# A change to a kernel

A Trainium2 kernel in raw Bass. Each change is traced through the code before it is run; then its result is given, and at the end why.

## The inputs

From the reference program:

~~~python
D_MODEL = 2048
BATCH = 1
SEQ = 256
DEPTH = 2
CHUNK = 64
Q_BLOCK = 128
EPS = 1e-6
M_HEADS = 4
M_DQK = 128
M_DV = 256
F_HEADS = 8
F_DH = 128
G_HEADS = 4
G_DK = 256
G_DV = 512
G_RANK = 16
G_TAU = 16.0
D_FF = 5632
CONV_W = 3
N_EVEN = (DEPTH + 1) // 2
N_ODD = DEPTH // 2
EVEN_SIZES = (M_HEADS * M_DQK, M_HEADS * M_DQK, M_HEADS * M_DV, M_HEADS * M_DV, 2 * M_HEADS,
              F_HEADS * F_DH, F_HEADS * F_DH, F_HEADS * F_DH, F_HEADS)
EVEN_IN = sum(EVEN_SIZES)
EVEN_OUT = M_HEADS * M_DV + F_HEADS * F_DH
ODD_SIZES = (G_HEADS * G_DK, G_HEADS * G_DK, G_HEADS * G_DV, G_HEADS * G_DV, G_RANK)
ODD_IN = sum(ODD_SIZES)
ODD_OUT = G_HEADS * G_DV
kernel_name = "hybrid_mlstm_fox_gla_convffn_block"
_drawn_inputs = setup_inputs
def setup_inputs(seed: int = 0) -> dict:
    key = jax.random.key(seed)
    ks = jax.random.split(key, 24)
    nrm = jax.random.normal
    d = D_MODEL
    x = nrm(ks[0], (BATCH, SEQ, d), jnp.float32)
    c = nrm(ks[1], (BATCH, d), jnp.float32)
    ada_w = nrm(ks[2], (DEPTH, d, 6 * d), jnp.float32) * (0.5 * d ** -0.5)
    ada_b = 0.02 * nrm(ks[3], (DEPTH, 6 * d), jnp.float32)
    norm_w = 1.0 + 0.05 * nrm(ks[4], (DEPTH, 4, d), jnp.float32)
    even_in_w = nrm(ks[5], (N_EVEN, d, EVEN_IN), jnp.float32) * d ** -0.5
    i_b = 0.1 * nrm(ks[6], (N_EVEN, M_HEADS), jnp.float32)
    f_b = jnp.linspace(3.0, 6.0, M_HEADS)[None, :] + 0.1 * nrm(ks[7], (N_EVEN, M_HEADS), jnp.float32)
    m_gate_b = jnp.concatenate([i_b, f_b], axis=-1)
    m_norm_w = 1.0 + 0.05 * nrm(ks[8], (N_EVEN, M_HEADS * M_DV), jnp.float32)
    fox_f_b = jnp.linspace(1.0, 4.0, F_HEADS)[None, :] + 0.1 * nrm(ks[9], (N_EVEN, F_HEADS), jnp.float32)
    even_out_w = nrm(ks[10], (N_EVEN, EVEN_OUT, d), jnp.float32) * EVEN_OUT ** -0.5
    odd_in_w = nrm(ks[11], (N_ODD, d, ODD_IN), jnp.float32) * d ** -0.5
    gla_a_w2 = nrm(ks[12], (N_ODD, G_RANK, G_HEADS * G_DK), jnp.float32) * G_RANK ** -0.5
    gla_a_b = 0.1 * nrm(ks[13], (N_ODD, G_HEADS * G_DK), jnp.float32)
    gla_norm_w = 1.0 + 0.05 * nrm(ks[14], (N_ODD, G_HEADS * G_DV), jnp.float32)
    odd_out_w = nrm(ks[15], (N_ODD, ODD_OUT, d), jnp.float32) * ODD_OUT ** -0.5
    ffn_in_w = nrm(ks[16], (DEPTH, d, 2 * D_FF), jnp.float32) * d ** -0.5
    ffn_conv_w = nrm(ks[17], (DEPTH, CONV_W, 1, 2 * D_FF), jnp.float32) * CONV_W ** -0.5
    ffn_conv_b = 0.02 * nrm(ks[18], (DEPTH, 2 * D_FF), jnp.float32)
    ffn_out_w = nrm(ks[19], (DEPTH, D_FF, d), jnp.float32) * D_FF ** -0.5
    return {"x": x, "c": c, "ada_w": ada_w, "ada_b": ada_b, "norm_w": norm_w,
            "even_in_w": even_in_w, "m_gate_b": m_gate_b, "m_norm_w": m_norm_w,
            "fox_f_b": fox_f_b, "even_out_w": even_out_w, "odd_in_w": odd_in_w,
            "gla_a_w2": gla_a_w2, "gla_a_b": gla_a_b, "gla_norm_w": gla_norm_w,
            "odd_out_w": odd_out_w, "ffn_in_w": ffn_in_w, "ffn_conv_w": ffn_conv_w,
            "ffn_conv_b": ffn_conv_b, "ffn_out_w": ffn_out_w}
def setup_inputs(seed=0):
    import zlib
    import numpy as np
    out = dict(_drawn_inputs(seed))
    spreads = {}
    factors = {'m_norm_w': 4.709, 'gla_a_b': 3.974, 'gla_norm_w': 3.87, 'ffn_conv_b': 3.638}
    for name, (base, spread) in spreads.items():
        noise = np.random.default_rng([zlib.crc32(name.encode()), seed]).standard_normal(out[name].shape)
        drawn = base * np.exp(spread * noise) if base else spread * noise
        out[name] = jnp.asarray(drawn.astype(out[name].dtype))
    for name, factor in factors.items():
        out[name] = (out[name] * factor).astype(out[name].dtype)
    return out
~~~

## The kernel

This version passes the check below. Parts that the changes do not touch are left out, as marked.

~~~python
from contextlib import ExitStack
import numpy as np
import concourse.bass as bass
from concourse import mybir
F32 = mybir.dt.float32
F32R = mybir.dt.float32r
U8 = mybir.dt.uint8
ALU = mybir.AluOpType
ACT = mybir.ActivationFunctionType
AX_X = mybir.AxisListType.X
P = 128
T = 256
# ... lines 13 to 21 left out
CONV_W = 3
GATES = 16
UNIT = DK * P
# ... lines 25 to 31 left out
FF_GROUPS = (16, 16, 12)
LEVELS = 8
NEG = -1e30
class Phase:
    def __init__(self, kind, layer, bodies, units, ada, group=0, dest=0, side=None, side0=0):
        self.kind, self.layer, self.bodies, self.units, self.ada = kind, layer, bodies, units, ada
        self.group, self.dest, self.side, self.side0 = group, dest, side, side0
        self.per_body = sum(ada)
        self.k_units = len(range(0, FF_GROUPS[group], 4)) if kind == "ff_down" else 4
        self.tokens = kind in ("values", "mixed", "ff_down")
        self.tiles = units // self.k_units if self.tokens else units
        self.sums = kind == "mixed" or (kind == "ff_down" and group == len(FF_GROUPS) - 1)
        self.norms = (kind == "gates" and layer == 1) or (kind == "ff_up" and group == 0)
        self.peel = self.head = 0
    def place(self, n, t, a, pairs):
        self.n0, self.t0, self.a0, self.pairs = n, t, a, pairs
        self.end = n + self.bodies * self.units
        self.a_end = a + self.bodies * self.per_body
        self.closes = self.per_body > 0 and self.a_end % PIECES == 0
        pairs += 2 * self.bodies if self.kind == "ff_up" else 0
        return self.end, t + self.bodies * self.tiles, self.a_end, pairs
# ... lines 53 to 63 left out
def plan():
    no, down = (0,) * 4, (1, 2, 2, 1) * 4
    phases = [Phase("gates", 0, 1, 1, (0,)),
              Phase("values", 0, 1, 8, (2,) * 8, dest=M_HEADS * M_DV),
              Phase("columns", 0, 2, 4, (3,) * 4, dest=MQ, side="fox"),
              Phase("values", 0, 1, 8, (3, 2) * 4, side="fox", side0=2),
              Phase("columns", 0, 2, 4, (2,) * 4, dest=MO, side="mlstm"),
              Phase("mixed", 0, 1, 16, (0, 0, 0, 1, 1, 2, 2, 2, 2, 2, 2, 2, 2, 2, 0, 0)),
              Phase("ff_up", 0, 8, 4, (1,) * 4, 0), Phase("ff_down", 0, 1, 16, down, 0),
              Phase("ff_up", 0, 8, 4, (1,) * 4, 1), Phase("ff_down", 0, 1, 16, down, 1),
              Phase("ff_up", 0, 6, 4, (1,) * 4, 2),
              Phase("ff_down", 0, 1, 12, (1, 2, 2, 1, 2, 2, 1, 2, 2, 1, 0, 0), 2),
              Phase("gates", 1, 1, 1, (0,)),
              Phase("columns", 1, 4, 4, (2,) * 4, dest=GQ, side="decay"),
              Phase("values", 1, 2, 8, (0,) * 8, side="gla"),
              Phase("columns", 1, 2, 8, (0,) * 8, dest=GR, side="gla", side0=2),
              Phase("mixed", 1, 1, 16, (0, 0, 0, 0, 0, 1, 1, 1, 1, 1, 1, 1, 1, 0, 0, 0)),
              Phase("ff_up", 1, 8, 4, (1,) * 4, 0), Phase("ff_down", 1, 1, 16, no * 4, 0),
              Phase("ff_up", 1, 8, 4, no, 1), Phase("ff_down", 1, 1, 16, no * 4, 1),
              Phase("ff_up", 1, 6, 4, no, 2), Phase("ff_down", 1, 1, 12, no * 3, 2)]
    state = (0, 0, 2 * PIECES, 0)
    for ph in phases:
        state = ph.place(*state)
        starts_gla = ph.side == "gla" and ph.side0 == 0
        ph.head = int(starts_gla or ph.sums or ph.norms or ph.kind in ("ff_up", "ff_down"))
        if ph.side == "mlstm" or (ph.side == "gla" and ph.kind == "columns"):
# ... lines 90 to 95 left out
PHASES, UNITS = plan()
X_PIECES = ((0, 0, 1024), (0, 1024, 1024), (1, 0, 1024), (1, 1024, 512), (1, 1536, 512))
S_Y, S_X = 16, 24
S_R, S_RHO, S_EPS, S_WARM = 64, 66, 68, 69
CHUNKS = D // 512
PAUSE = next(ph for ph in PHASES if ph.side == "gla").a0
EARLY_END = next(ph for ph in PHASES if ph.side == "mlstm").a0
assert (EARLY_END - 2 * PIECES) % EARLY_SLOTS == 0
def piece_slot(ph, k):
    a = ph.a0 - 2 * PIECES + k
    if ph.a0 < EARLY_END:
        assert ph.bodies == 1 or ph.per_body % EARLY_SLOTS == 0
        return a % EARLY_SLOTS, a // EARLY_SLOTS, ph.per_body // EARLY_SLOTS
    early = EARLY_END - 2 * PIECES
    return ((a - early) % ADA_SLOTS, early // EARLY_SLOTS + (a - early) // ADA_SLOTS, ph.per_body // ADA_SLOTS)
V_ADAB = 0
V_NORM = V_ADAB + SECTIONS * DK
V_MNORM = V_NORM + LAYERS * 4 * DK
V_GNORM = V_MNORM + M_HEADS * M_DV // P
V_AB = V_GNORM + G_HEADS * G_DV // P
V_GATEB = V_AB + G_HEADS * G_DK // P
V_COEF = V_GATEB + 1
V_CONV = V_COEF + M_HEADS + F_HEADS
FF_TILES = 2 * D_FF // P
# ... lines 120 to 126 stand in the diff
        self.sem, self.base, self.at, self.extra = sem, start, start, 0
    def tick(self, k=1):
        self.at = self.at + k
        self.extra += k
        return k
    def step(self, k=1):
        self.tick(k)
        return self.at
    def enter(self, i, per):
        self.base, self.per, self.extra = self.at, per, 0
        self.at = self.at + i * per
    def leave(self, trips):
        assert self.extra == self.per, (self.extra, self.per)
        self.at = self.base + trips * self.per
def repeat(eng, ph, body):
    at = 0
    while at < ph.bodies:
        stop = at
        while stop < ph.bodies and not ph.straight(stop):
            stop += 1
        ph.now = at
        if stop - at > 1:
            with eng.Fori(at, stop) as i:
                body(i)
# ... lines 151 to 156 left out
def program(nc, w_dram, head_dram, ada_dram, c_dram, vec_dram, x_dram, ident_dram, causal_dram, blocks_dram, w2_dram, row_dram,
            out_dram):
    with ExitStack() as ctx:
# ... lines 160 to 168 left out
        region = sb("region", [P, REGION])
        mid = nc.alloc_sbuf_tensor_at("mid", [P, 16, 2 * T], F32R, offset=region_at)
        x = sb("x", [P, TB, D])
        y = sb("y", [P, DK, T])
        act = sb("act", [P, DK, 2 * T], F32R)
        raw = sb("raw", [P, RAW_SLOTS, UNIT])
        hi = sb("hi", [P, SPLIT_SLOTS, UNIT], F32R)
        lo = sb("lo", [P, SPLIT_SLOTS, UNIT], F32R)
        piece = sb("piece", [P, ADA_SLOTS, PIECE])
        cond = sb("cond", [P, D])
        part = sb("part", [P, 2 * PIECES])
        vec = sb("vec", [P, V_END])
        mod = sb("mod", [P, SECTIONS, DK])
        alpha = sb("alpha", [P, DK])
        gamma = sb("gamma", [P, DK])
        ident = sb("ident", [P, P])
        ones = sb("ones", [P, T])
        causal = sb("causal", [P, TB, T])
        blocks = sb("blocks", [P, LEVELS, P], U8)
        gates = sb("gates", [GATES, T])
        extra = sb("extra", [P, 4 * T])
        stat = sb("stat", [P, 72])
        yf = flat(y[:, :, :])
        yt = split2(yf)
# ... lines 193 to 198 stand in the diff
        gamma_rows = region[0:DK, V_AT + 7 * T:V_AT + 7 * T + P]
        gamma_row = region[:, V_AT + 8 * T:V_AT + 16 * T]
        pieces = [piece[:, 0, :], piece[:, 1, :], yf[:, 0:PIECE], yf[:, PIECE:2 * PIECE]]
        gate_t1 = region[0:GATES, MO * T:(MO + 1) * T]
        gate_t2 = region[0:GATES, (MO + 1) * T:(MO + 2) * T]
        gate_rows = extra[0:GATES, 0:T]
        def row(k):
            return extra[0:GATES, (1 + k) * T:(2 + k) * T]
        def fox_part(k, a, b):
            return region[:, (MO + 4 * k + a) * T:(MO + 4 * k + b) * T]
        def fox_q(k):
            return fox_part(k, 0, 1)
        def fox_v(k):
            return split2(fox_part(k, 1, 2))
        def fox_l(k):
            return split2(fox_part(k, 2, 4))
        def m_part(k, a, b):
            return region[:, (FQ + 5 * k + a) * T:(FQ + 5 * k + b) * T]
        def m_q(k):
            return m_part(k, 0, 1)
        def m_v(k):
            return split2(m_part(k, 1, 3))
        def m_l(k):
            return split2(m_part(k, 3, 5))
        pf = flat(piece[:, :, :])
        g_q, g_k, g_a, g_r = (pf[:, k * 2 * T:(k + 1) * 2 * T] for k in range(4))
        g_e = extra[:, 0:2 * T]
        g_s = split2(extra[:, 2 * T:4 * T])
        g_w2 = extra[0:G_RANK, :]
# ... lines 228 to 231 left out
        def g_decay(h):
            return region[:, bass.ds((GR + 8 + 2 * h) * T, 2 * T)]
        def halves(ap, b, right):
            return ap.rearrange("p (n two c) -> p n two c", two=2, c=b)[:, :, right, :]
        bank = [ctx.enter_context(nc.psum_tensor(f"bank{k}", [P, 512], F32)) for k in range(8)]
# ... lines 237 to 239 left out
        s_unit = sem("unit_done")
        s_evac = sem("tile_evacuated")
# ... lines 242 to 246 left out
        s_in = {k: sem(f"loaded_{k}") for k in ("c", "vec", "x", "ident", "causal", "blocks")}
# ... lines 248 to 250 left out
        s_v = sem("vector_step")
# ... lines 252 to 300 left out
        def unit(ph, i, j):
            return ph.n0 + i * ph.units + j
        def fox_pair(ph, i, j):
            return ph.side0 + (i if ph.units == 4 else j // 4), j % 4
        @block.sync
        def _(sp):
# ... lines 307 to 309 left out
            def load_unit(n, slot):
                src = w_dram[bass.ds(n, 1)].rearrange("a p n -> p (a n)")
                sp.dma_start(raw[:, slot, :], src).then_inc(s_raw[slot], 16)
            def load_piece(a, slot):
                src = ada_dram[bass.ds(a, 1)].rearrange("a p n -> p (a n)")
                sp.dma_start(pieces[slot], src).then_inc(s_piece[slot], 16)
            for kt in range(DK):
                for k in range(4):
# ... lines 318 to 321 left out
                    sp.dma_start(region[:, slot * PIECE:(slot + 1) * PIECE], src).then_inc(s_head[slot], 16)
                if kt == 0:
                    sp.dma_start(vec[:, :], vec_dram).then_inc(s_in["vec"], 16)
# ... lines 325 to 338 left out
            sp.dma_start(extra[:, :], blocks_dram).then_inc(s_in["blocks"], 16)
            for ph in PHASES:
                def body(i, ph=ph):
                    k = 0
                    for j in range(ph.units):
# ... lines 344 to 365 left out
                if ph.kind == "gates" and ph.layer == 1:
# ... lines 367 to 377 left out
        def _(sc):
# ... lines 379 to 382 left out
            def split_next(ph, i, j):
# ... lines 384 to 386 left out
                split(unit(ph, i, j) + 1, m % SPLIT_SLOTS, m % RAW_SLOTS,
                      HEAD_USES + m // RAW_SLOTS + i * (ph.units // RAW_SLOTS) + 1)
# ... lines 389 to 406 left out
            def pre_norm(ph):
                q = 2 * ph.layer + int(ph.kind == "ff_up")
                sh = 6 * ph.layer + 3 * int(ph.kind == "ff_up")
# ... lines 410 to 432 left out
            def square_y(ph, chunk):
                m = 2 * ph.layer + int(ph.kind == "ff_down")
                for tb in range(TB):
                    if tb == 0:
                        sc.wait_ge(s_yt, CHUNKS * m + chunk + 1)
                    else:
                        sc.wait_ge(s_evac, 2 + ph.t0 + chunk + 1)
# ... lines 440 to 455 left out
            def gate_ln():
                sc.wait_ge(s_evac, 2 + 1)
                sc.activation(gate_t1, gates[:, :], ACT.Abs).then_inc(s["gate_abs_exp"], 1)
# ... lines 459 to 462 left out
            def u_tile(k):
                return region[:, bass.ds(k * T, T)]
            def column(c):
                return stat[:, c:c + 1]
            def before_split(ph, i, j):
                if ph.side == "fox":
# ... lines 469 to 475 left out
                if ph.side == "mlstm" and j == 0:
# ... lines 477 to 481 left out
                if ph.side == "gla" and j == 0:
# ... lines 483 to 488 left out
                    sc.activation(g_q, region[:, bass.ds(GQ * T + h * 2 * T, 2 * T)], ACT.Copy)
                    sc.activation(g_k, region[:, bass.ds(GK * T + h * 2 * T, 2 * T)], ACT.Copy)
# ... lines 491 to 503 left out
            def after_split(ph, i, j):
                if ph.side == "fox":
# ... lines 506 to 519 left out
                if ph.side == "mlstm":
                    for k in range(2):
                        done = 2 * i + k + 1
                        if j == 1:
                            sc.wait_ge(s["mlstm_max_ready"], done)
                            for tb in range(TB):
                                sc.activation(column(8 * k + 4 + tb),
                                              stat[:, bass.ds(32 + tb * GATES + M_HEADS + 2 * i + k, 1)], ACT.Exp,
# ... lines 528 to 544 left out
                if ph.side == "decay":
                    if j == 1:
# ... lines 547 to 549 left out
                        for dh in range(2):
                            z_ps, bias = bank[4][:, dh * T:(dh + 1) * T], vec[:, bass.ds(V_AB + 2 * i + dh, 1)]
                            sc.activation(region[:, bass.ds((GR + 8 + 2 * i + dh) * T, T)], z_ps, ACT.Identity,
# ... lines 553 to 582 left out
            def gate_function(ph, c):
                _, gated, gate0, func = tail(ph)
                sc.wait_ge(s_evac, 2 + ph.t0 - (0 if c == gated[-1] else 4))
                at_ = region[:, (gate0 + 4 * c) * T:(gate0 + 4 * c + 4) * T]
# ... lines 587 to 619 left out
            def head():
# ... lines 621 to 639 left out
                for b in range(0, 8, 2):
                    at = (FQ + 2 * b) * T
                    sc.activation(region[:, at:at + 2 * T], bank[b][:, :], ACT.Copy).then_inc(s_hea, 1)
            head()
            def gelu(ph, q, slot):
                sc.wait_ge(s_evac, 2 + ph.t0 + 2 * q + 2)
                sc.wait_ge(s_mul, ph.pairs + q + 1)
                sc.activation(gelu_g[:, slot, :], conv_g[:, slot, :], ACT.Gelu_apprx_tanh).then_inc(s_gelu, 1)
            def to_mid(ph, q, slot):
                sc.wait_ge(s_mul, ph.pairs + q + 3)
                sc.activation(flat(mid[:, bass.ds(q, 1), 0:T]), ff_m[:, slot, :], ACT.Copy).then_inc(s_mh, 1)
            for ph in PHASES:
                if ph.norms:
                    q = 2 * ph.layer + int(ph.kind == "ff_up")
# ... lines 654 to 656 left out
                if ph.kind == "values" and ph.layer == 0 and ph.side is None:
# ... lines 658 to 660 left out
                def body(i, ph=ph):
                    for j in range(ph.units):
# ... lines 663 to 669 left out
                        if ph.kind == "ff_up" and not (first_body(i) and j < 2):
# ... lines 671 to 676 left out
                        if ph.sums:
                            if ph.kind == "ff_down" and j == 1:
                                sc.activation(stat[:, S_WARM:S_WARM + 1], stat[:, S_EPS:S_EPS + 1], ACT.Sqrt)
                            if j > 0 and ph.token_unit(j - 1)[3]:
                                square_y(ph, ph.tiles * i + ph.token_unit(j - 1)[0])
                            elif j == 0 and i > 0:
                                square_y(ph, ph.tiles * i - 1)
                if ph.kind == "ff_up" and ph.group > 0:
# ... lines 685 to 691 left out
        def _(gp):
# ... lines 693 to 695 left out
            for ph in PHASES:
                if ph is PHASES[0]:
                    gp.wait_ge(s_in["blocks"], 16)
                    gp.tensor_copy(blocks[:, :, :].rearrange("p l t -> p (l t)"), extra[:, :])\
                      .then_inc(s["masks_ready"], 1)
                if ph.kind == "values" and ph.layer == 0 and ph.side is None:
                    gp.wait_ge(s_evac, 2 + ph.t0 + ph.tiles)
                    gp.wait_ge(s["gate_columns_ready"], 1)
                    with gp.Fori(0, F_HEADS // 2) as i:
                        gp.wait_ge(s["fox_attended"], 2 * (i + 1))
                        for k in range(2):
                            gp.tensor_copy(fox_v(k), values[:, :, bass.ds(M_HEADS * M_DV + 2 * P * i + P * k, P)])\
                              .then_inc(s["fox_values_staged"], 1)
                if ph.side == "mlstm":
                    gp.wait_ge(s_evac, 2 + ph.t0)
                    gp.wait_ge(s["fox_stored"], 2 + F_HEADS)
                    with gp.Fori(0, M_HEADS // 2) as i:
                        gp.wait_ge(s["mlstm_squares_summed"], 2 * (i + 1))
                        for k in range(2):
                            gp.tensor_copy(m_v(k), values[:, :, bass.ds(512 * i + 256 * k, 256)])\
                              .then_inc(s["mlstm_values_staged"], 1)
                if ph.side == "gla" and ph.side0 == 0:
                    def stage_values(h, ph=ph):
                        gp.wait_ge(s_evac, 2 + ph.t0 + h + 1)
                        if not first_body(h):
                            gp.wait_ge(s["gla_squares_summed"], h)
                        gp.tensor_copy(g_v, values[:, :, bass.ds(h * G_DV, G_DV)]).then_inc(s["gla_values_staged"], 1)
# ... lines 723 to 725 left out
                if ph.kind == "ff_up":
                    def body(i, ph=ph):
                        for slot in range(2):
                            p = ph.pairs + 2 * i + slot + 1
                            at_ = bass.ds(2 * i + slot, 1)
# ... lines 731 to 738 left out
        def _(ve):
            own = Tally(s_v)
            roots = Tally(s_root)
            def mine():
                ve.wait_ge(s_v, own.at)
# ... lines 744 to 752 left out
            def summed(src, half, at_):
                return ve.scalar_tensor_tensor(out=src, in0=src, scalar=1.0, in1=cond[:, half * PIECE:(half + 1) * PIECE],
                                               op0=ALU.mult, op1=ALU.mult, accum_out=part[:, bass.ds(at_, 1)])
            def close_section(sec):
                two = part[:, sec % 2 * PIECES:(sec % 2 + 1) * PIECES].rearrange("p (k two) -> p k two", two=2)
                ve.wait_ge(s_mac, (sec + 1) * PIECES)
                ve.tensor_tensor(mod[:, sec, :], two[:, :, 0], two[:, :, 1], ALU.add).then_inc(s_pair, 1)
                ve.wait_ge(s_pair, sec + 1)
                ve.tensor_tensor(mod[:, sec, :], mod[:, sec, :], vec[:, V_ADAB + sec * DK:V_ADAB + (sec + 1) * DK],
                                 ALU.add).then_inc(s_mod, 1)
            def rstd(dst, src, width):
                mean(dst, src, width)
                rooted(dst)
            def mean(dst, src, width):
                ve.tensor_scalar(dst, src, 1.0 / width, EPS, ALU.mult, ALU.add).then_inc(s_mean, 1)
            def rooted(dst):
                ve.wait_ge(s_root, roots.step())
                ve.reciprocal(dst, dst).then_inc(s_v, own.tick())
                mine()
            def norm_weight(layer, part):
# ... lines 773 to 775 left out
                ve.scalar_tensor_tensor(out=alpha[:, :], in0=mod[:, scl, :], scalar=1.0, in1=vec[:, w:w + DK],
                                        op0=ALU.add, op1=ALU.mult).then_inc(s_alpha, 1)
            def x_sum(q, tb):
                ve.wait_ge(s_xsq, len(X_PIECES) * q + (2, 5)[tb])
                ve.tensor_reduce(stat[:, S_RHO + tb:S_RHO + tb + 1], stat[:, S_X + 3 * tb:S_X + 3 * tb + 3], AX_X,
                                 ALU.add).then_inc(s_mean, 1)
# ... lines 782 to 785 left out
            def pre_norm(ph):
                q = 2 * ph.layer + int(ph.kind == "ff_up")
                sh = 6 * ph.layer + 3 * int(ph.kind == "ff_up")
                def scaled(p):
                    ve.wait_ge(s_tp, 8 * (q - 1) + p + 1)
                    for kt in (2 * p, 2 * p + 1):
                        i_ = ve.tensor_scalar(y[:, kt, :], bank[4 + p % 4][:, (kt % 2) * T:(kt % 2 + 1) * T],
                                              alpha[:, kt:kt + 1], mod[:, sh, kt:kt + 1], ALU.mult, ALU.add)
# ... lines 794 to 809 left out
            def gate_weight(layer, part):
                w = V_NORM + (4 * layer + 2 * part + 1) * DK
                ve.wait_ge(s_mod, 6 * layer + 3 * part + 3)
                ve.tensor_tensor(gamma[:, :], mod[:, 6 * layer + 3 * part + 2, :], vec[:, w:w + DK],
# ... lines 814 to 827 left out
            def post_norm(ph, between):
# ... lines 829 to 833 left out
                ve.tensor_reduce(r, split2(stat[:, S_Y:S_Y + TB * CHUNKS]), AX_X, ALU.add).then_inc(s_mean, 1)
# ... lines 835 to 838 left out
                for k, (tb, at, size) in enumerate(X_PIECES):
# ... lines 840 to 842 left out
                    ve.scalar_tensor_tensor(out=x_at, in0=yt[:, tb, at:at + size], scalar=r[:, tb:tb + 1], in1=x_at,
                                            op0=ALU.mult, op1=ALU.add).then_inc(s_x, 1)
# ... lines 845 to 848 left out
            def gate_rows_ready():
                ve.wait_ge(s["gate_log_ready"], 1)
                ve.scalar_tensor_tensor(out=gate_t2, in0=gates[:, :], scalar=0.0, in1=gate_t1, op0=ALU.min,
                                        op1=ALU.subtract).then_inc(s_v, own.tick())
                mine()
                ve.wait_ge(s["masks_ready"], 1)
                ve.tensor_tensor_scan(gate_rows, ones[0:GATES, :], gate_t2, 0.0, ALU.mult, ALU.add)\
                  .then_inc(s_v, own.tick())
                mine()
                ve.tensor_copy(gate_rows[0:M_HEADS, :], gates[0:M_HEADS, :]).then_inc(s["gate_rows_ready"], 1)
            def row_of(k, head):
                ve.wait_ge(s["gate_rows_ready"], 1)
                return ve.tensor_scalar(row(k), gate_rows, vec[0:GATES, bass.ds(V_COEF + head, 1)], None, ALU.mult)
            def before_split(ph, i, j):
                if ph.side == "fox":
# ... lines 864 to 867 left out
                if ph.side == "mlstm" and j == 0:
# ... lines 869 to 883 left out
            def normed(l_, at_):
                ve.reciprocal(stat[:, at_:at_ + 2], stat[:, at_:at_ + 2]).then_inc(s_v, own.tick())
                mine()
# ... lines 887 to 889 left out
            def masked_max(l_, bank_, at_):
                ve.tensor_tensor(l_, split2(bank_[:, :]), causal[:, :, :], ALU.add).then_inc(s_v, own.tick())
                mine()
                ve.tensor_reduce(stat[:, at_:at_ + 2], l_, AX_X, ALU.max).then_inc(s_v, own.tick())
                mine()
            def grow(h, lv):
# ... lines 896 to 898 left out
                ve.tensor_tensor(halves(g_r, c, 0), halves(g_r, c, 0),
                                 halves(g_a, c, 1)[:, :, c - 1:c].broadcast_to(of), ALU.add)\
                  .then_inc(s_v, own.tick())
                mine()
                ve.tensor_tensor(halves(g_a, c, 1), halves(g_a, c, 1),
                                 halves(g_a, c, 0)[:, :, c - 1:c].broadcast_to(of), ALU.add)\
                                   .then_inc(s["gla_level_exponents"], 1)
            def scale(h, lv):
# ... lines 907 to 909 left out
                ve.tensor_tensor(halves(g_q, b, 1), halves(region[:, bass.ds(GQ * T + h * 2 * T, 2 * T)], b, 1),
                                 g_e[:, 0:T].rearrange("p (n c) -> p n c", c=b), ALU.mult)
                ve.tensor_tensor(halves(g_k, b, 0), halves(region[:, bass.ds(GK * T + h * 2 * T, 2 * T)], b, 0),
# ... lines 913 to 922 left out
            def after_split(ph, i, j):
                if ph.side == "fox":
# ... lines 925 to 936 left out
                if ph.side == "mlstm" and j == 1:
# ... lines 938 to 942 left out
                    for k in range(2):
                        ve.wait_ge(s["mlstm_exp_ready"], 2 * i + k + 1)
                        for tb in range(TB):
                            i_ = ve.tensor_tensor_reduce(m_l(k)[:, tb, :], m_l(k)[:, tb, :],
                                                         bank[5 + 2 * k][:, tb * T:(tb + 1) * T], 1.0, 0.0, ALU.mult,
                                                         ALU.add, stat[:, 8 * k + 2 + tb:8 * k + 3 + tb])
                        i_.then_inc(s_v, own.tick())
                        mine()
                        den = stat[:, 8 * k + 2:8 * k + 4]
                        ve.scalar_tensor_tensor(out=den, in0=den, scalar=-1.0, in1=den, op0=ALU.mult, op1=ALU.max)\
                          .then_inc(s_v, own.tick())
                        mine()
                        ve.tensor_tensor(den, den, stat[:, 8 * k + 4:8 * k + 6], ALU.max).then_inc(s_v, own.tick())
                        mine()
                        normed(m_l(k), 8 * k + 2).then_inc(s["mlstm_weights_ready"], 1)
                if ph.side == "gla":
                    h = ph.side0 + i
                    if j == 0:
                        if not first_body(h):
                            ve.wait_ge(s["gla_attended"], h)
                        ve.memset(g_s[:, :, :], 0.0).then_inc(s_v, own.tick())
                        mine()
# ... lines 965 to 971 left out
            def gla_mean(heads):
                ve.wait_ge(s["gla_squares_summed"], heads)
                ve.tensor_scalar(g_rstd, bank[5][:, T:2 * T], 1.0 / (G_DV * G_DK), EPS, ALU.mult, ALU.add)\
                  .then_inc(s["gla_mean_ready"], 1)
            def gla_normed(heads):
# ... lines 977 to 979 left out
                for dv in range(4):
                    t = 4 * (heads - 1) + dv
                    i_ = ve.scalar_tensor_tensor(out=flat(y[:, bass.ds(t, 1), :]),
                                                 in0=bank[6 + dv // 2][:, (dv % 2) * T:(dv % 2 + 1) * T],
                                                 scalar=vec[:, bass.ds(V_GNORM + t, 1)], in1=g_rstd,
# ... lines 985 to 989 left out
            def mlstm_normed(i, k):
                rooted(m_q(k))
                for dv in range(2):
                    t = 4 * i + 2 * k + dv
                    i_ = ve.scalar_tensor_tensor(out=flat(y[:, bass.ds(t, 1), :]),
                                                 in0=bank[5 + 2 * k][:, dv * T:(dv + 1) * T],
                                                 scalar=vec[:, bass.ds(V_MNORM + t, 1)], in1=m_q(k),
                                                 op0=ALU.mult, op1=ALU.mult)
                i_.then_inc(s["mlstm_stored"], 1)
            def after_evac(ph, i, j):
                if ph.side == "fox":
                    pair, r = fox_pair(ph, i, j)
                    if r == 3:
                        for k in range(2):
                            ve.wait_ge(s["fox_attended"], 2 + 2 * pair + k + 1)
                            ve.tensor_copy(flat(y[:, bass.ds(8 + 2 * pair + k, 1), :]), bank[4 + k][:, 0:T])\
                              .then_inc(s["fox_stored"], 1)
                if ph.side == "mlstm" and j == 3 and i == 0:
# ... lines 1008 to 1016 left out
            def gate(ph, c):
# ... lines 1018 to 1020 left out
                ve.tensor_tensor(four, four, split2(region[:, (gate0 + 4 * c) * T:(gate0 + 4 * c + 4) * T], 4),
# ... lines 1022 to 1064 left out
            ve.memset(stat[:, S_EPS:S_EPS + 1], EPS).then_inc(s_v, own.tick())
            mine()
            ve.sem_inc(s_lo, RAW_SLOTS)
            ve.sem_inc(s_evac, 2)
# ... lines 1069 to 1072 left out
            def head_modulation(kt):
                ve.wait_ge(s_mac, 4 * kt + 4)
                for sec in (1, 0):
                    two = part[:, sec * PIECES + 2 * kt:sec * PIECES + 2 * kt + 2]
                    i_ = ve.scalar_tensor_tensor(out=mod[:, sec, kt:kt + 1], in0=two[:, 0:1], scalar=two[:, 1:2],
                                                 in1=vec[:, V_ADAB + sec * DK + kt:V_ADAB + sec * DK + kt + 1],
                                                 op0=ALU.add, op1=ALU.add)
                i_.then_inc(s_v, own.tick())
                mine()
                ve.scalar_tensor_tensor(out=alpha[:, kt:kt + 1], in0=mod[:, 1, kt:kt + 1], scalar=1.0,
                                        in1=vec[:, V_NORM + kt:V_NORM + kt + 1], op0=ALU.add,
# ... lines 1084 to 1088 left out
            def head():
# ... lines 1090 to 1094 left out
                for kt in range(DK):
                    for k in range(4):
# ... lines 1097 to 1099 left out
                        summed(region[:, slot * PIECE:(slot + 1) * PIECE], k % 2, sec * PIECES + 2 * kt + k % 2)\
                          .then_inc(s_mac, 1)
                    if kt == 0:
                        ve.wait_ge(s_in["vec"], 16)
# ... lines 1104 to 1113 left out
                for b in range(1, 8, 2):
                    at = (FQ + 2 * b) * T
                    ve.tensor_copy(region[:, at:at + 2 * T], bank[b][:, :]).then_inc(s_hev, 1)
            head()
            for ph in PHASES:
# ... lines 1119 to 1121 left out
                if ph.kind == "values" and ph.layer == 0 and ph.side is None:
                    gate_rows_ready()
                if ph.side == "fox" and ph.side0 == 0:
# ... lines 1125 to 1132 left out
                def body(i, ph=ph, late_gamma=late_gamma):
                    k = 0
                    def sum_piece(k):
                        a = ph.a0 + i * ph.per_body + k
                        first = isinstance(a, int) and a % PIECES == 0
                        if first and (k > 0 or ph.side == "mlstm" or not first_body(i)):
                            close_section(a // PIECES - 1)
                        slot, use, per_body = piece_slot(ph, k)
                        ve.wait_ge(s_piece[slot], 16 * (use + i * per_body + 1))
                        start_ = (ph.a0 + ph.now * ph.per_body + k) % (2 * PIECES) - ph.now * ph.per_body
                        summed(pieces[slot], k % 2, start_ + i * ph.per_body).then_inc(s_mac, 1)
                    for j in range(ph.units):
                        before_split(ph, i, j)
                        if not (ph.norms and first_body(i) and j == 0):
                            split_next(ph, i, j)
                        after_split(ph, i, j)
                        if ph.kind == "mixed" and first_body(i):
                            gate_work(ph, j)
                            if j == 0:
                                gate_weight(ph.layer, 0)
                        if ph.sums:
                            if j == (2 if ph.kind == "mixed" else 3):
                                gamma_to_rows(ph)
                            if j in late_gamma:
                                by_gamma(ph, late_gamma.index(j))
                        if ph.kind == "columns" and ph.side == "gla" and i == ph.bodies - 1 and j == ph.units - 1:
                            mixer = PHASES[PHASES.index(ph) + 1]
                            gate(mixer, 0)
                            gate(mixer, 1)
                        if ph.ada[j] > 0:
                            sum_piece(k)
                        n = unit(ph, i, j)
# ... lines 1165 to 1170 stand in the diff
                            at_ = bass.ds(ph.dest + (i * ph.tiles + tile) * 512, 512)
                            for tb in range(TB):
                                tok_ps = bank[2 * (tile_no % 2) + tb][:, :]
                                if ph.kind == "values":
                                    i_ = ve.tensor_copy(values[:, tb, at_], tok_ps)
                                elif ph.kind == "ff_down" and ph.group > 0:
                                    i_ = ve.tensor_tensor(yt[:, tb, at_], yt[:, tb, at_], tok_ps, ALU.add)
                                else:
                                    i_ = ve.tensor_copy(yt[:, tb, at_], tok_ps)
                                if ph.sums and tb == 0:
                                    i_.then_inc(s_yt, 1)
                            i_.then_inc(s_evac, 1)
                        elif ph.kind == "gates":
# ... lines 1184 to 1191 stand in the diff
                            ch = V_CONV + (ph.layer * FF_TILES + 2 * sum(FF_GROUPS[:ph.group]) + j) * (CONV_W + 1)
# ... lines 1193 to 1206 stand in the diff
                        for more in range(1, ph.ada[j]):
                            sum_piece(k + more)
                        k += ph.ada[j]
                per = OWN.get((ph.kind, ph.side), 0)
                if ph.kind in ("mixed", "columns") and ph.side in (None, "mlstm"):
                    ph.head = ph.bodies
                    repeat(ve, ph, body)
                else:
                    base = own.at
                    def counted(i, base=base, per=per):
                        own.at, own.extra = base + i * per, 0
                        body(i)
                        assert own.extra == per, (ph.kind, ph.side, own.extra)
                    repeat(ve, ph, counted)
                    own.at = base + per * ph.bodies
                def between(ph=ph):
                    if ph.closes and ph.side != "fox":
                        close_section(ph.a_end // PIECES - 1)
                    if ph.sums and ph is not PHASES[-1]:
                        norm_weight(*((ph.layer, 1) if ph.kind == "mixed" else (ph.layer + 1, 0)))
                if ph.sums:
                    post_norm(ph, between)
                else:
                    between()
        @block.tensor
        def _(pe):
# ... lines 1233 to 1279 left out
            def transposes(dst, src):
                for tb, sb_ in ((0, 0), (1, 0), (1, 1)):
                    i_ = pe.transpose(dst[:, sb_ * T + tb * P:sb_ * T + (tb + 1) * P],
                                      src[:, tb, sb_ * P:(sb_ + 1) * P], ident[:, :])
                return i_
            def fox_work(ph, i, j):
                pair, r = fox_pair(ph, i, j)
                for k in range(2):
                    done = 2 * pair + k + 1
                    if r == 0:
# ... lines 1290 to 1292 left out
                        for tb in range(TB):
                            dst = bank[4 + k][:, tb * T:(tb + 1) * T]
                            pe.matmul(dst, fox_q(k)[:, tb * P:(tb + 1) * P],
                                      region[:, bass.ds((FK + k + 2 * pair) * T, T)], start=True, stop=False)
                            i_ = pe.matmul(dst, ones[0:GATES, 0:P], row(k), start=False, stop=True)
# ... lines 1298 to 1307 left out
            def mlstm_work(ph, i, j):
                for k in range(2):
                    done = 2 * i + k + 1
                    if j == 0:
# ... lines 1312 to 1314 left out
                        for tb in range(TB):
                            pe.matmul(bank[4 + 2 * k][:, tb * T:(tb + 1) * T], ones[0:GATES, 0:P], row(k),
                                      start=True, stop=True)
                            i_ = pe.matmul(bank[5 + 2 * k][:, tb * T:(tb + 1) * T], m_q(k)[:, tb * P:(tb + 1) * P],
                                           region[:, bass.ds((MK + k) * T + i * 2 * T, T)], start=True, stop=True)
# ... lines 1320 to 1323 left out
                    if j == 2:
                        pe.wait_ge(s["mlstm_values_staged"], done)
                        pe.wait_ge(s["mlstm_weights_staged"], done)
                        for dv in range(2):
                            dst = bank[5 + 2 * k][:, dv * T:(dv + 1) * T]
                            pe.matmul(dst, m_v(k)[:, 0, dv * P:(dv + 1) * P], m_l(k)[:, 0, :], start=True, stop=False)
                            i_ = pe.matmul(dst[:, P:T], m_v(k)[:, 1, dv * P:(dv + 1) * P], m_l(k)[:, 1, P:T],
# ... lines 1331 to 1338 left out
            def product(h, lv):
# ... lines 1340 to 1345 left out
                dst = bank[5 - lv % 2]
                for tb in range(1 if lv == LEVELS else TB):
                    t0 = P if lv == LEVELS else tb * P
                    for dh in range(2):
                        i_ = pe.matmul(dst[:, tb * P:(tb + 1) * P], g_k[:, dh * T + tb * P:dh * T + (tb + 1) * P],
                                       g_q[:, dh * T + t0:dh * T + t0 + P], start=dh == 0, stop=dh == 1)
                i_.then_inc(s["gla_level_product"], 1)
            def decay_work(ph, i, j):
                if j == 0:
                    pe.wait_ge(s["loaded_a_w2"], 16)
                    pe.wait_ge(s_evac, 2 + ph.t0)
                    if not first_body(i):
                        pe.wait_ge(s["gla_gate_log_steps"], 3 * i)
                    for dh in range(2):
                        i_ = pe.matmul(bank[4][:, dh * T:(dh + 1) * T],
                                       g_w2[:, bass.ds((2 * i + dh) * P, P)], gates[:, :], start=True, stop=True)
# ... lines 1362 to 1369 left out
            def gla_work(ph, i, j):
# ... lines 1371 to 1375 left out
                else:
# ... lines 1377 to 1380 left out
                    for dv in range(4):
                        dst = bank[6 + dv // 2][:, (dv % 2) * T:(dv % 2 + 1) * T]
                        pe.matmul(dst, g_v[:, 0, dv * P:(dv + 1) * P], g_s[:, 0, :], start=True, stop=False)
                        i_ = pe.matmul(dst[:, P:T], g_v[:, 1, dv * P:(dv + 1) * P], g_s[:, 1, 0:P], start=False,
# ... lines 1385 to 1389 left out
                    pe.wait_ge(s["gla_level_used"], heads * (LEVELS + 1) + 1)
                for dv in range(4):
                    i_ = pe.matmul(bank[5][:, T:2 * T], ones[:, 0:P], g_sq[:, dv, :], start=dv == 0, stop=dv == 3)
                i_.then_inc(s["gla_squares_summed"], 1)
            pe.sem_inc(s_unit, SPLIT_SLOTS)
            pe.sem_inc(s["fox_attended"], 2)
            pe.sem_inc(s["mlstm_squares_summed"], 2)
            pe.wait_ge(s_ones, 1)
            pe.wait_ge(s_in["ident"], 16)
            head()
            for ph in PHASES:
                if ph is PHASES[1]:
                    pe.wait_ge(s_hea, 4)
                    pe.wait_ge(s_hev, 4)
                if ph.norms:
                    q = 2 * ph.layer + int(ph.kind == "ff_up")
                    keep_busy(q)
                    x_first_transposes(q)
                    for p in (4, 5):
                        x_transposes(q, p)
                if ph.side == "fox" and ph.side0 == 0:
                    pe.wait_ge(s["gate_rows_ready"], 1)
                    for tb in range(TB):
                        i_ = pe.transpose(bank[7][:, tb * GATES:(tb + 1) * GATES], gate_rows[:, tb * P:(tb + 1) * P],
                                          ident[0:GATES, 0:GATES])
# ... lines 1415 to 1421 stand in the diff
                            q = 2 * ph.layer + int(ph.kind == "ff_up")
                            if kt in (2, 4):
                                x_transposes(q, 5 + kt // 2)
                            pe.wait_ge(s_act, 8 * (q - 1) + kt // 2 + 1)
# ... lines 1426 to 1433 stand in the diff
                    tile, group, opens, closes = ph.token_unit(j)
                    tile_no = ph.t0 + tile
                    src = mid if ph.kind == "ff_down" else act
                    if opens:
                        pe.wait_ge(s_evac, ph.t0 + i * ph.tiles + tile + 1)
                    if ph.kind == "mixed" and first_body(i) and tile == 0:
                        pe.wait_ge(s["gated_lo_ready"], 4 * ph.layer + j // 2 + 1)
                    for q in range(4):
                        kt = 4 * group + q
                        if ph.kind == "ff_down" and first_body(i) and tile == 0:
                            pe.wait_ge(s_mid, ph.pairs - FF_GROUPS[ph.group] + kt + 1)
                        if ph.side == "gla" and q == 2:
                            gla_midway(ph, i, j)
                        w_hi, w_lo = hi[:, slot, q * 512:(q + 1) * 512], lo[:, slot, q * 512:(q + 1) * 512]
                        for tb in range(TB):
                            dst = bank[2 * (tile_no % 2) + tb][:, :]
                            x_hi = src[:, kt, tb * P:(tb + 1) * P]
                            x_lo = src[:, kt, T + tb * P:T + (tb + 1) * P]
                            pe.matmul(dst, x_hi, w_hi, start=opens and q == 0, stop=False)
                            pe.matmul(dst, x_hi, w_lo, start=False, stop=False)
                            i_ = pe.matmul(dst, x_lo, w_hi, start=False, stop=closes and q == 3)
                    return i_
                def body(i, ph=ph):
                    for j in range(ph.units):
                        slot = (ph.n0 + j) % SPLIT_SLOTS
                        pe.wait_ge(s_lo, RAW_SLOTS + unit(ph, i, j) + 1)
                        (tokens if ph.tokens else columns)(ph, i, j, slot).then_inc(s_unit, 1)
                        if ph.side is not None:
                            {"fox": fox_work, "mlstm": mlstm_work, "decay": decay_work, "gla": gla_work}[ph.side](ph, i, j)
# ... lines 1463 to 1478 left out
def kernel(x, c, ada_w, ada_b, norm_w, even_in_w, m_gate_b, m_norm_w, fox_f_b, even_out_w, odd_in_w, gla_a_w2,
# ... lines 1480 to 1488 left out
    parts = [[("gates", (3072, 3080), (6152, 6160)), ("values", (5128, 6152)),
              ("columns", (0, 512), (512, 1024)), ("values", (1024, 2048)), ("columns", (2048, 3072))],
             [("gates", (6144, 6160)), ("columns", (0, 1024), (1024, 2048)), ("values", (2048, 4096)),
              ("columns", (4096, 6144))]]
    units = np.zeros((UNITS, P, UNIT), np.float32)
    n = 0
    for layer in range(LAYERS):
        w = (even, odd)[layer]
        for kind, *spans in parts[layer]:
            cols = np.concatenate([w[:, a:b] for a, b in spans], axis=1)
            if kind == "gates":
                units[n].reshape(P, DK, P)[:, :, 0:GATES] = cols.reshape(DK, P, GATES).transpose(1, 0, 2)
                n += 1
            elif kind == "columns":
                for k in range(0, cols.shape[1], P):
                    units[n] = columns_unit(cols, slice(k, k + P))
                    n += 1
            else:
                got = values_units(cols)
                units[n:n + len(got)] = got
# ... lines 1509 to 1512 left out
        for i in range(mixer.bodies):
            for j in range(mixer.units):
                chunk, group = mixer.token_unit(j)[0:2]
                units[n] = rows[mixer.tiles * i + chunk, group]
                n += 1
        first = 0
        for tiles in FF_GROUPS:
            for k in range(first, first + tiles):
                for part in range(2):
                    at = part * D_FF + k * P
                    units[n] = columns_unit(ffn_in_w[layer], slice(at, at + P))
                    n += 1
            got = row_units(ffn_out_w[layer][first * P:(first + tiles) * P]).reshape(-1, P, UNIT)
            units[n:n + len(got)] = got
            n += len(got)
            first += tiles
# ... lines 1529 to 1533 left out
    vec = np.zeros((P, V_END), np.float32)
    vec[:, V_ADAB:V_NORM] = per_channel(ada_b)
    vec[:, V_NORM:V_MNORM] = per_channel(norm_w)
    vec[:, V_MNORM:V_GNORM] = per_channel(m_norm_w)
    vec[:, V_GNORM:V_AB] = per_channel(gla_norm_w)
    vec[:, V_AB:V_GATEB] = per_channel(gla_a_b)
    vec[0:GATES, V_GATEB] = np.concatenate([m_gate_b[0], fox_f_b[0]])
    for h in range(M_HEADS):
        vec[h, V_COEF + h] = 1.0
        vec[M_HEADS + h, V_COEF + h] = -1.0
    for h in range(F_HEADS):
        vec[2 * M_HEADS + h, V_COEF + M_HEADS + h] = -1.0
    vec[:, V_CONV:V_END] = conv
# ... lines 1547 to 1556 left out
    arrays = {
        "w_units": units,
# ... lines 1559 to 1561 left out
        "vectors": vec,
# ... lines 1563 to 1576 left out
~~~

## The check

Each version is built for the chip and then run in the instruction-level simulator with its race detector on. The run must end, and the outputs must be finite and agree with the reference within bounds. A version can fail by a data race, a semaphore race, a deadlock, NaN or inf, wrong values, a read of memory that it has not written, or a refusal by the build. The simulator fills memory that was never written with NaN and refuses most reads of bytes that still belong to an earlier tile. The race detector takes semaphore waits and drains, with what follows from them, as order. Queue order serves between TensorE's matmuls and transposes, except in the row-tile case below; on another engine it does not order a compute instruction's write after an earlier compute instruction's read, whatever the distance. It also counts as data races, when nothing orders them, two engines on one PSUM bank and 32-partition quadrant, reads included; two matmuls from different row tiles of one tiling mode into one bank and quadrant; and two Pool instructions in which different Q7 cores both read or both write the same 16 partitions, the cores being counted from each operand's start partition. A wait on an engine's compute instruction covers its earlier compute instructions. Most reads of SBUF or PSUM bytes last written under another tensor's name are refused, padding included.

## Change 1, to the kernel above

~~~diff
--- before.py
+++ after.py
@@ -120,7 +120,7 @@
 V_END = V_CONV + LAYERS * FF_TILES * (CONV_W + 1)
 V_AT = 32 * T
 REGION = V_AT + TB * D
-OWN = {("ff_up", None): 8, ("columns", "fox"): 6, ("values", "fox"): 12, ("columns", "mlstm"): 14,
+OWN = {("ff_up", None): 12, ("columns", "fox"): 6, ("values", "fox"): 12, ("columns", "mlstm"): 14,
        ("values", "gla"): 8, ("columns", "gla"): 8}
 class Tally:
     def __init__(self, sem, start=0):
@@ -193,6 +193,7 @@
         values = split2(region[:, V_AT:REGION])
         conv_a, conv_g, gelu_g, ff_m = (split2(region[:, V_AT + k * 2 * T:V_AT + (k + 1) * 2 * T], 2)
                                         for k in range(4))
+        ff_sum = extra[:, 0:T]
         diag = split2(region[:, V_AT:V_AT + T])
         zeros = region[0:1, V_AT + 5 * T:V_AT + 7 * T]
         junk = region[:, V_AT + T:V_AT + 5 * T]
@@ -1165,6 +1166,7 @@
                         tile, _, _, complete = ph.token_unit(j) if ph.tokens else (j, 0, True, True)
                         tile_no = ph.t0 + tile
                         tile_ps = bank[2 * (tile_no % 2)][:, 0:T]
+                        tile_parts = bank[2 * (tile_no % 2)][:, :].rearrange("p (b t) -> p t b", b=2)
                         if complete:
                             ve.wait_ge(s_unit, SPLIT_SLOTS + n + 1)
                         if ph.tokens and complete:
@@ -1184,8 +1186,8 @@
                             bias = vec[0:GATES, V_GATEB:V_GATEB + 1] if ph.layer == 0 else 0.0
                             ve.tensor_scalar(gates[:, :], tile_ps[0:GATES], bias, None, ALU.add).then_inc(s_evac, 1)
                         elif ph.kind == "columns":
-                            ve.tensor_copy(region[:, bass.ds((ph.dest + ph.units * i + j) * T, T)], tile_ps)\
-                              .then_inc(s_evac, 1)
+                            ve.tensor_reduce(region[:, bass.ds((ph.dest + ph.units * i + j) * T, T)], tile_parts, AX_X,
+                                             ALU.add).then_inc(s_evac, 1)
                         elif ph.kind == "ff_up":
                             slot, is_g = j // 2, j % 2
                             out_ = (conv_g if is_g else conv_a)[:, slot, :]
@@ -1193,14 +1195,17 @@
                             ch = ch + i * ph.units * (CONV_W + 1)
                             if not is_g:
                                 ve.wait_ge(s_mul, (ph.pairs + slot + 1) + 2 * i)
-                            ve.tensor_scalar(out_, tile_ps, vec[:, bass.ds(ch + 2, 1)], vec[:, bass.ds(ch + 3, 1)],
+                            ve.wait_ge(s_evac, 2 + ph.t0 + i * ph.tiles + tile)
+                            ve.tensor_reduce(ff_sum, tile_parts, AX_X, ALU.add).then_inc(s_v, own.tick())
+                            mine()
+                            ve.tensor_scalar(out_, ff_sum, vec[:, bass.ds(ch + 2, 1)], vec[:, bass.ds(ch + 3, 1)],
                                              ALU.mult, ALU.add).then_inc(s_v, own.tick())
                             mine()
-                            ve.scalar_tensor_tensor(out=out_[:, 1:T], in0=tile_ps[:, 0:T - 1],
+                            ve.scalar_tensor_tensor(out=out_[:, 1:T], in0=ff_sum[:, 0:T - 1],
                                                     scalar=vec[:, bass.ds(ch + 1, 1)], in1=out_[:, 1:T],
                                                     op0=ALU.mult, op1=ALU.add).then_inc(s_v, own.tick())
                             mine()
-                            ve.scalar_tensor_tensor(out=out_[:, 2:T], in0=tile_ps[:, 0:T - 2],
+                            ve.scalar_tensor_tensor(out=out_[:, 2:T], in0=ff_sum[:, 0:T - 2],
                                                     scalar=vec[:, bass.ds(ch, 1)], in1=out_[:, 2:T],
                                                     op0=ALU.mult, op1=ALU.add).then_inc(s_evac, 1)
                         after_evac(ph, i, j)
@@ -1415,7 +1420,8 @@
                     i_.then_inc(s["gate_transposed"], 1)
                 def columns(ph, i, j, slot):
                     pe.wait_ge(s_evac, ph.t0 + i * ph.tiles + j + 1)
-                    dst = bank[2 * ((ph.t0 + j) % 2)][:, 0:T]
+                    both = bank[2 * ((ph.t0 + j) % 2)][:, :]
+                    dst = both[:, 0:T]
                     for at in range(DK):
                         kt = at
                         if first_body(i) and j == 0 and ph.norms and kt % 2 == 0:
@@ -1426,8 +1432,11 @@
                         if ph.side == "gla" and at == DK // 2:
                             gla_midway(ph, i, j)
                         w_hi, w_lo = hi[:, slot, kt * P:(kt + 1) * P], lo[:, slot, kt * P:(kt + 1) * P]
-                        pe.matmul(dst, w_hi, act[:, kt, 0:T], start=at == 0, stop=False)
-                        pe.matmul(dst, w_hi, act[:, kt, T:2 * T], start=False, stop=False)
+                        if ph.kind == "gates":
+                            pe.matmul(dst, w_hi, act[:, kt, 0:T], start=at == 0, stop=False)
+                            pe.matmul(dst, w_hi, act[:, kt, T:2 * T], start=False, stop=False)
+                        else:
+                            pe.matmul(both, w_hi, act[:, kt, :], start=at == 0, stop=False)
                         i_ = pe.matmul(dst, w_lo, act[:, kt, 0:T], start=False, stop=at == DK - 1)
                     return i_
                 def tokens(ph, i, j, slot):
~~~

### Trace

1. The hunks in order.
 - `OWN[("ff_up", None)]`: 8 becomes 12, the ticks of `s_v` per body.
 - New view `ff_sum = extra[:, 0:T]`, no new allocation.
 - New view `tile_parts` of bank 0 or 2, shaped [P, 256, 2].
 - "columns" evacuation: `tensor_copy` of `tile_ps` becomes `tensor_reduce` of `tile_parts` into `region`.
 - "ff_up" evacuation: a new wait on `s_evac`, a reduce into `ff_sum`, `mine()`; the three taps read `ff_sum` instead of PSUM.
 - `columns` on the tensor queue: `both`, 512 columns of the bank, with `dst` its left half.
 - Two 256-wide matmuls become one 512-wide matmul, except for "gates".

2. Arithmetic. `act` is [P, DK, 2T]; columns 0:256 hold the high part and 256:512 the low part, as the old pair of matmuls shows. The new `pe.matmul(both, w_hi, act[:, kt, :], ...)` puts w_hi·hi in columns 0:256 and w_hi·lo in 256:512. `w_lo` times hi goes to `dst`. Summing the halves gives the old three products. `"p (b t) -> p t b"` with b=2 makes b innermost, at step 256, and `AX_X` reduces it to [P, 256]. Element t becomes column t plus column 256+t, which is what is needed.

3. Do the written-bits survive? At `at == 0` the 512-wide matmul has `start=True`: it clears the bank's bits and writes all 512 columns. The next, `w_lo`, has `start=False` and adds on 0:256, whose bits are set. At `at` = 7 and 15 both halves accumulate. No matmul with `stop=True` writes the right half; the Trainium skill's PSUM page says the last flag acts as no flag at all and that hardware allows a synchronised read of a partial sum. One 512-column fp32 output is exactly one 2 KiB bank, and the moving operand is 512 wide, as `w_hi` already is in `tokens`.

4. Does "gates" remain consistent? It still writes only `dst`, and its evacuation reads `tile_ps[0:GATES]`, the left half. `tile_parts` is built for every kind but used only by "columns" and "ff_up", both of which take the `else` branch. No stale right half is read.

5. Could the wider write meet another user of banks 0 and 2? `pe.wait_ge(s_evac, ph.t0 + i * ph.tiles + j + 1)`: tile number n needs n+1, and with the initial 2 this means n-1 tiles evacuated, so n-2, the prior owner of the bank, is done. For tile 0 that is 1, satisfied by the initial 2; for tile 3 it is 4, so tiles 0 and 1 are evacuated. The side work uses banks 4 to 7. The head's eight banks are read out before `PHASES[1]` by `s_hea` and `s_hev`, and "columns" starts only at `PHASES[2]`. The tokens that precede use bank 2·parity for tb=0 under the same counter. The bank chosen by `(ph.t0 + j) % 2` agrees with `tile_no % 2`, since `tile` is `j` for these kinds. `keep_busy` has its body left out; a bank already carrying a tile would be the same conflict at the old width.

6. The inputs of the merged matmul: the low half of `act` was formerly read by the second matmul right after the first, with nothing between. The same `s_act` wait stands before both, so reading the halves together moves no read ahead of a wait.

7. `OWN`. Per ff_up unit the ticks are now reduce, `tensor_scalar` and the first `scalar_tensor_tensor`: 3. Four units make 12, matching the table and the assertion `own.extra == per`. The last tap still increments `s_evac`. In trip i=3 `own.at` begins at base+36, unit 0 waits for base+37, and unit 3 ends at base+48. "columns" has no tick before or after, so its entries stand.

8. Is `ff_sum` overwritten while the previous tile's last tap still reads it? Queue order does not serve for a write after a read on this engine. The new wait is `s_evac >= 2 + t0 + i*4 + j`. For i=0, j=0 it is 2+t0, all earlier phases' tiles. For i=0, j=1 it is 3+t0, met only by tile 0's last tap, the last reader of `ff_sum`. For i=7, j=3 it is 2+t0+31, the tile before the last. The count is exact because each tile adds one, and all increments are Vector's own, so no deadlock: the waited increment is earlier on the same queue.

9. Reads after writes on `ff_sum`: the reduce increments `s_v`, `mine()` waits, then tap 2 reads it. Each later tap follows another `mine()`, which also orders `out_`. The last two taps read `ff_sum[:, 0:T-1]` and `[:, 0:T-2]`, inside the written 256 columns.

10. Who else uses `extra[:, 0:T]`? `blocks` is loaded before the sync queue's loop over `PHASES`, and its Pool copy happens in `PHASES[0]`. `gate_rows` occupies partitions 0:16 of these columns and is consumed by fox and mlstm work, `row_of` included. In layer 1 `g_e` covers 0:2T, written for the gla levels and read by Vector in `scale`; `g_w2` covers 0:4T in its rows and is read by decay matmuls. All these finish before "mixed" ends. Before ff_up, Vector has waited on `s_unit` for mixed tiles, which covers earlier TensorE reads. Its own reads are covered by the first `s_evac` wait of step 8, whose increment comes from a later Vector instruction. The scalar writes to `g_e` precede Vector reads that were waited for. `g_s` lies in 2T:4T and does not overlap.

11. Does the load of `g_w2` for layer 1 overwrite a live `ff_sum`? Its lines, 367 onwards, are left out, so its explicit waits are unseen. The sync queue reaches "gates" of layer 1 only after issuing the loads of earlier units. The last ff_up of layer 0 is followed by 12 ff_down units, and raw slots are freed by low-part splits, credited through `ve.sem_inc(s_lo, RAW_SLOTS)` and `split_next` on Vector. A unit of 2048 fp32 is 8 KiB per partition, so a raw ring of a dozen would take 96 KiB beside `region` (48 KiB), `act` (32), `x` and `y` (16 each): no room. Waiting for a slot late in ff_down therefore follows Vector splits queued after the last ff_up tap. The decay matmuls then read bytes the DMA wrote, not a sum; both carry the tensor name `extra`.

12. Legality. A Vector reduce with one PSUM input and an fp32 SBUF output is allowed. The last two taps now have two SBUF tensor inputs, both starting at partition 0, so no quadrant mismatch. The `s_mul` wait on `conv_a` stays in place, and no wait was removed.

13. Weighing. The riskiest new access is the `ff_sum` write: within a phase the new `s_evac` wait closes it, and between phases the ordering of steps 10 and 11 does. The sums, counts and bank ownership agree. What remains is only unseen uses of `extra`. The forecast is that the version passes.

Verdict before the run: it passes the check (chance of passing: 88 in 100).

### Result

The version passed the check. It also gave the right result on a Trainium2 chip.

## Why change 1 passed

A near version failed with a data race:

~~~text
RaceCondition: Single-core race (core 0)
WRITE(extra) without proper synchronization with prior op READ(extra) which is DVE instruction #514, but this WRITE is only synchronized with DVE instructions through #513.
[cut]
~~~

From that version to this one:

~~~diff
--- before.py
+++ after.py
@@ -1196,4 +1196,5 @@
                             if not is_g:
                                 ve.wait_ge(s_mul, (ph.pairs + slot + 1) + 2 * i)
+                            ve.wait_ge(s_evac, 2 + ph.t0 + i * ph.tiles + tile)
                             ve.tensor_reduce(ff_sum, tile_parts, AX_X, ALU.add).then_inc(s_v, own.tick())
                             mine()
~~~

The change puts one shared buffer, `ff_sum = extra[:, 0:T]`, between PSUM and the three taps of every "ff_up" tile. The last tap reads `ff_sum[:, 0:T - 2]` and increments only `s_evac`, not `s_v`, so no `mine()` call before the next tile's reduce covers it. The next tile's `ve.tensor_reduce(ff_sum, ...)` overwrites those bytes on the same engine, and by the check's rule queue order there does not order a write after an earlier read.

The line that closes this is `ve.wait_ge(s_evac, 2 + ph.t0 + i * ph.tiles + tile)`. Its value counts every earlier tile, so it is reached only when the previous tile's last tap has completed.

The near version lacks exactly that line. Its message names a write of `extra` against a read by "DVE instruction #514", with the write synchronized only "through #513". Likely #514 is the last tap and #513 the tap before it, the last one that `mine()` waits for; the message does not print the instructions.

The arithmetic holds as well: the left half gathers w_hi·hi and w_lo·hi, the right half w_hi·lo, and the reduce adds them. The 512-wide first matmul with `start=at == 0` clears and writes the whole bank.

The trace in hindsight. The forecast was right. Step 8 decided it: the last tap increments `s_evac` alone, and the new wait counts 2+t0 for the first tile, 3+t0 for the second and 2+t0+31 for the last of eight bodies of four. Step 7's 3 ticks per unit and 12 per body recount correctly.

Step 3 holds: `w_hi` in `tokens` is a 512-wide moving operand, and the `w_lo` matmul with `start=False` adds on 0:256. 

Step 11 rested on left-out lines and on a ring size bounded only by the space in SBUF. Step 10 assumed, from unseen lines, when the earlier users of `extra` finish. The pass settles both doubts for the checker's run.

To carry over. When a value once read from alternating PSUM banks is staged in one reused SBUF buffer on the Vector engine, find which semaphore the buffer's last reader increments, and check that the next write waits for that count.
